# A change to a kernel

A Trainium2 kernel in raw Bass. Each change is traced through the code before it is run; then its result is given, and at the end why.

## The inputs

From the reference program:

~~~python
D_MODEL = 1024
BATCH = 1
SEQ = 256
DEPTH = 2
DEC_BATCH = 8
DEC_SEQ = 4
PAST_LEN = 2048
PAGE_SIZE = 128
N_MIXERS = 2
N_GLA_LAYERS = (DEPTH + 1) // 2
N_MLSTM_LAYERS = DEPTH // 2
N_DENSE_LAYERS = (DEPTH + 1) // 2
N_MOE_LAYERS = DEPTH // 2
QK_W = D_MODEL // 2
V_W = D_MODEL
GLA_HEADS = 4
GLA_DK = QK_W // GLA_HEADS
GLA_DV = V_W // GLA_HEADS
GLA_RANK = 16
GLA_TAU = 16.0
GLA_IN = 2 * QK_W + 2 * V_W + GLA_RANK
MLSTM_HEADS = 8
MLSTM_DK = QK_W // MLSTM_HEADS
MLSTM_DV = V_W // MLSTM_HEADS
GATE_CAP = 15.0
FORGET_BIAS = 3.0
MLSTM_IN = 2 * QK_W + 2 * V_W + 2 * MLSTM_HEADS
CHUNK = 64
D_FF = 2816
N_EXPERTS = 8
TOP_K = 2
D_FF_EXPERT = 3584
EPS = 1e-6
F32 = jnp.float32
kernel_name = 'gla_mlstm_hybrid_moe_decode_step'
~~~

The reference program's inputs, by name, type and shape:

~~~text
x_prompt: float32 [1, 256, 1024]
x_sample: float32 [8, 4, 1024]
state_gla_S: float32 [1, 8, 4, 128, 256]
state_mlstm_C: float32 [1, 8, 8, 64, 128]
state_mlstm_n: float32 [1, 8, 8, 64]
state_mlstm_m: float32 [1, 8, 8]
norm_mix: float32 [2, 1024]
norm_ffn: float32 [2, 1024]
norm_final: float32 [1024]
gla_w_in: float32 [1, 1024, 3088]
gla_w_a2: float32 [1, 16, 512]
gla_b_a: float32 [1, 512]
gla_g_norm: float32 [1, 4, 256]
gla_w_out: float32 [1, 1024, 1024]
mlstm_w_in: float32 [1, 1024, 3088]
mlstm_b_gate: float32 [1, 16]
mlstm_g_norm: float32 [1, 8, 128]
mlstm_w_out: float32 [1, 1024, 1024]
ffn_w_gu: float32 [1, 1024, 5632]
ffn_w_down: float32 [1, 2816, 1024]
moe_w_router: float32 [1, 1024, 8]
moe_b_router: float32 [1, 8]
moe_w_gu: float32 [1, 8, 1024, 7168]
moe_w_down: float32 [1, 8, 3584, 1024]
~~~

## The kernel

This version passes the check below. Parts that the changes do not touch are left out, as marked.

~~~python
from contextlib import ExitStack
import concourse.bass as bass
from concourse import mybir
F32 = mybir.dt.float32
F32R = mybir.dt.float32r
I32 = mybir.dt.int32
U32 = mybir.dt.uint32
ALU = mybir.AluOpType
ACT = mybir.ActivationFunctionType
AX_X = mybir.AxisListType.X
P = 128
D = 1024
KT = D // P
NP_, NB, NS = 256, 8, 4
NSM = NB * NS
T = NP_ + NSM
L = 128
NC = NP_ // L
TT = 3
TS = [(0, P), (P, P), (NP_, NSM)]
# ... lines 21 to 29 left out
CAP = 96
MORE = 5
ITEMS = NE + MORE + 1
SLOT = 2048
COLS = SLOT // KT
# ... lines 35 to 52 left out
STACK = 3 * NSM
# ... lines 54 to 56 left out
def bank_plan():
# ... lines 58 to 126 left out
        for tt in range(2):
# ... lines 128 to 158 left out
            for h in range(MH):
                if h == 3:
                    use("L1r7", 7)
                use(f"L1nb{h}", (0, 5, 3)[h % 3])
            for m in range(8):
                use(f"L1w{m}", 3 + m % 5)
        if layer == 0:
            use("Fss", 3)
            for f in range(FFT):
                base = 0 if (f % 2 == 0) else 4
                use(f"Fg{f}", base)
                use(f"Fu{f}", base + 1)
            for m in range(8):
                use(f"Fw{m}", [2, 3, 6, 7][m % 4])
    use("Mlog", 2)
    for kt in range(KT):
        use(f"Mx{kt}", kt % 2)
    use("Mrank", 0)
    use("Mga0", 1)
    use("Mga1", 3)
    use("Mgt", 7)
    return uses, turns
GB, UB, YB, TB, MB = (0, 1), (2, 3), (4, 5), 6, 7
LAST = ((GB[0], 0), (GB[1], 0), (UB[0], 0), (UB[1], 0), (TB, 0), (MB, 1))
GAB = (GB[1], UB[1])
GATE_ROW = 32
LOW_ROW = 32
LOOP_TURNS = {0: 4, 1: 4, 2: 4, 3: 4, 4: 1, 5: 1, 6: STEPS, 7: 1}
ROWS = T + CAP
MANY = 4096
def trunk_kernel(nc, ins, outs):
    uses, static_turns = bank_plan()
    (y_p, y_s, S_p, C_p, n_p, m_p, S_s, C_s, n_s, m_s) = outs
    h_rows = nc.dram_tensor("h_rows", [ROWS, D], F32, kind="Internal").ap()
    x_rows = nc.dram_tensor("x_rows", [ROWS, D], F32, kind="Internal").ap()
    with ExitStack() as ctx:
        def sb(name, shape, dt=F32):
            return ctx.enter_context(nc.sbuf_tensor(name, shape, dt))
        def sem(name):
            return ctx.enter_context(nc.semaphore(name))
        with nc.sbuf_tensor("ring", [P, RING * SLOT], F32) as ring:
            pass
        ring_lo = sb("ring_lo", [P, RING * SLOT], F32R)
        xT = sb("xT", [P, KT, T])
        with nc.sbuf_tensor("hT_split", [P, KT * T], F32R) as hT_split:
            pass
        hT = sb("hT", [P, KT, T])
        rbc = sb("rbc", [P, 2, T])
        psum = [ctx.enter_context(nc.psum_tensor(f"bank{b}", [P, 512], F32)) for b in range(8)]
        ident = sb("ident", [P, P])
        ones = sb("ones", [P, P])
        before = sb("before", [P, P])
# ... lines 211 to 219 left out
        slot_no = sb("slot_no", [P, CAP])
# ... lines 221 to 266 left out
        tab_pos = sb("tab_pos", [P, ITEMS * TT])
# ... lines 268 to 345 left out
        def es(name, shape, dt=F32):
            return expert_mem.enter_context(nc.sbuf_tensor(name, shape, dt))
        w_hi = es("w_hi", [P, SPLIT, SLOT], F32R)
        w_lo = es("w_lo", [P, SPLIT, SLOT], F32R)
        xg_hi = es("xg_hi", [P, KT, CAP], F32R)
        xg_lo = es("xg_lo", [P, KT, CAP], F32R)
        aT_hi = [es("aT_hi", [P, 4, CAP], F32R)[:, :, :]]
        aT_lo = [es("aT_lo", [P, 4, CAP], F32R)[:, :, :]]
        for n, a in enumerate((aT_hi, aT_lo)):
            at = 3 * WIDE + n * 4 * CAP
            a.append(hT_split[:, at:at + 4 * CAP].rearrange("p (f c) -> p f c", f=4))
        h_tok = es("h_tok", [P, TT, D])
        x_acc = es("x_acc", [P, TT, D])
        hT_flat = hT[0:CAP, :, :].rearrange("p k t -> p (k t)")
        sg = hT_flat[:, 0:2 * WIDE].rearrange("p (a n) -> p a n", a=2)
        act = hT_flat[:, 2 * WIDE:3 * WIDE]
        ye_hi = es("ye_hi", [CAP, D], F32R)
        ye_lo = es("ye_lo", [CAP, D], F32R)
        selT = es("selT", [CAP, TT * P], F32R)
        sel = es("sel", [P, TT, CAP])
        gate_token = es("gate_token", [P, TT, 2])
        slot_gate = es("slot_gate", [CAP, 1])
        gate_next = es("gate_next", [CAP, 1])
        pad_row = es("pad_row", [CAP, 1])
# ... lines 370 to 375 stand in the diff
        par_loaded = sem("par_loaded")
        small_loaded = sem("small_loaded")
        late_loaded = sem("late_loaded")
        x_loaded = sem("x_loaded")
        p_zero = sem("p_zero")
        qz_zero = sem("qz_zero")
        slot_loaded = [sem(f"slot_loaded{s}") for s in range(RING)]
        fhi_ready = sem("fhi_ready")
        flo_ready = sem("flo_ready")
        mlo_ready = sem("mlo_ready")
        qhi_first = sem("qhi_first")
        qlo_first = sem("qlo_first")
        hhi_ready = sem("hhi_ready")
        hlo_ready = sem("hlo_ready")
        ffa_ready = sem("ffa_ready")
        whi_ready = sem("whi_ready")
        wlo_ready = sem("wlo_ready")
        hi_ready = sem("hi_ready")
        split_used = sem("split_used")
        part_used = sem("part_used")
        bank_full = [sem(f"bank_full{b}") for b in range(8)]
        bank_free = [sem(f"bank_free{b}") for b in range(8)]
# ... lines 398 to 410 left out
        qg_ready = sem("qg_ready")
        kend_ready = sem("kend_ready")
        S_loaded = [sem(f"S_loaded{b}") for b in range(NB)]
        S_stored = sem("S_stored")
        S_last = sem("S_last")
        kb_ready = sem("kb_ready")
        kx_ready = sem("kx_ready")
        rowx_stacked = sem("rowx_stacked")
        v3hi_ready = sem("v3hi_ready")
        k3hi_ready = sem("k3hi_ready")
        k3_ready = sem("k3_ready")
        qm_ready = sem("qm_ready")
        own_done = sem("own_done")
        osq_ready = sem("osq_ready")
        mean_ready = sem("mean_ready")
        rowx_ready = sem("rowx_ready")
        f_ready = sem("f_ready")
        decay_parts_ready = sem("decay_parts_ready")
        weight_parts_ready = sem("weight_parts_ready")
        og_ready = sem("og_ready")
        thi_ready = sem("thi_ready")
# ... lines 432 to 437 stand in the diff
        outlo_ready = sem("outlo_ready")
        tanh_ready = sem("tanh_ready")
        fabs_ready = sem("fabs_ready")
        fln_ready = sem("fln_ready")
        mexpo_ready = sem("mexpo_ready")
        mexp_ready = sem("mexp_ready")
        q_half = sem("q_half")
        dmp_ready = sem("dmp_ready")
        dexp_ready = sem("dexp_ready")
        qw_ready = sem("qw_ready")
        norm_ready = sem("norm_ready")
        n_new_ready = sem("n_new_ready")
        prompt_S_stored = sem("prompt_S_stored")
        prompt_C_stored = sem("prompt_C_stored")
        small_stored = sem("small_stored")
        pad_zero = sem("pad_zero")
        tok_cleared = sem("tok_cleared")
        w_rt_scaled = sem("w_rt_scaled")
        g_loaded = sem("g_loaded")
        hg_ready = sem("hg_ready")
# ... lines 458 to 479 left out
        last_ready = sem("last_ready")
# ... lines 481 to 504 left out
        def full(name):
            b, k = uses[name]
            return bank_full[b], k + 1
        def copied(name):
            b, k = uses[name]
            return bank_free[b], k + 1
        def loop_full(b, k, i):
            return bank_full[b], i * LOOP_TURNS[b] + (static_turns[b] + k + 1)
        def loop_before(b, k, i):
            return bank_free[b], i * LOOP_TURNS[b] + (static_turns[b] + k)
# ... lines 515 to 539 left out
        QUARTER = SLOT // 4
# ... lines 541 to 565 left out
        def split_free(eng, j, i):
            if j == SPLIT - 1:
                eng.wait_ge(bank_full[YB[1]], i + static_turns[YB[1]])
# ... lines 569 to 571 left out
            else:
                kind, nth, x = expert_order[j - SPLIT]
                if kind != "d" and x == 1:
                    eng.wait_ge(*loop_full((GB if kind == "g" else UB)[nth % 2], nth // 2, i))
# ... lines 576 to 585 left out
        def turned_hi(ac, nth, i):
            ac.wait_ge(*loop_full(TB, nth, i))
            ac.activation(aT_hi[nth % 2], psum[TB][:, 0:4 * CAP].rearrange("p (f c) -> p f c", f=4), ACT.Copy).then_inc(hi_ready, 1)
        block = ctx.enter_context(nc.Block())
        @block.sync
        def _(sp):
            def small(dst, src, done=small_loaded):
                sp.dma_start(dst, src, allow_slow_non_contiguous=True).then_inc(done, 16)
            small(par_rows[0:16, :], ins["norm_mix"].rearrange("l (t p) -> (l t) p", p=P), par_loaded)
            small(par_rows[16:32, :], ins["norm_ffn"].rearrange("l (t p) -> (l t) p", p=P), par_loaded)
            small(par_rows[32:36, :], ins["gla_b_a"].rearrange("l (t p) -> (l t) p", p=P), par_loaded)
            small(par_rows[36:44, :], ins["gla_g_norm"].rearrange("l h (t p) -> (l h t) p", p=P), par_loaded)
            small(par_rows[44:52, :], ins["mlstm_g_norm"].rearrange("l h p -> (l h) p"), par_loaded)
            for i, (src, _) in enumerate(static_loads):
                dst, s = slot(i)
                if i == 3:
                    small(w_lr[:, :, :], ins["gla_w_in"][0, :, 3072:3088].rearrange("(t p) n -> p t n", p=P))
                    small(w_a2[:, :], ins["gla_w_a2"][0])
                    small(w_rt[:, :, :], ins["moe_w_router"][0].rearrange("(t p) n -> p t n", p=P))
                    small(b_rt[:, :], ins["moe_b_router"].broadcast_to([P, NE]))
                    small(g_final[:, :], ins["norm_final"].rearrange("(a n) -> a n", a=1).broadcast_to([P, D]))
                    small(b_i[:, :], ins["mlstm_b_gate"][0, 0:MH].rearrange("(h a) -> h a", a=1))
                    small(b_f[GATE_ROW:GATE_ROW + MH, :], ins["mlstm_b_gate"][0, MH:2 * MH].rearrange("(h a) -> h a", a=1))
                    small(m_chunk[:, 0, NC:NC + NB], ins["state_mlstm_m"][0].rearrange("b h -> h b"))
# ... lines 610 to 613 left out
                if 4 <= i < 8:
                    a, g = divmod(i - 4, 2)
                    small(w_gate[:, a, g, :, :], ins["mlstm_w_in"][0, a * 4 * P:(a + 1) * 4 * P, 3072 + g * MH:3072 + (g + 1) * MH]
                          .rearrange("(t p) n -> p t n", p=P), late_loaded)
                if 8 <= i < 16:
                    a, j = divmod(i - 8, 4)
                    small(n_sm[64 * a:64 * a + 64, j, :], ins["state_mlstm_n"][0].rearrange("b (j a) k -> a j k b", a=2)[a, j], late_loaded)
            w_gu, w_dn = ins["moe_w_gu"][0], ins["moe_w_down"][0]
            def load(e, j):
                kind, nth, x = expert_order[j]
                dst, s = expert_slot(j)
                if kind == "d":
                    r = nth * WIDE + x * 2 * P
                    src = w_dn[bass.ds(e, 1), r:r + 2 * P, :].rearrange("e (t p) n -> p (e t) n", p=P)
                else:
                    c = nth * WIDE + (FE if kind == "u" else 0)
                    src = w_gu[bass.ds(e, 1), x * HALF * P:(x + 1) * HALF * P, c:c + WIDE].rearrange("e (t p) n -> p (e t) n", p=P)
# ... lines 631 to 651 left out
            n_items = sp.value_load(tab_i[0:1, 15:16], min_val=NE, max_val=NE + MORE)
            with sp.Fori(NE - 1, n_items) as i:
                e = sp.value_load(tab_i[0:1, bass.ds(i, 1)], min_val=0, max_val=NE - 1)
                load_pass(i, e)
                following = sp.value_load(tab_i[0:1, bass.ds(i + 1, 1)], min_val=0, max_val=NE - 1)
                load_first(i, following)
            for n in range(2 * (TT - 1)):
                tt, half = divmod(n + 2, 2)
                t0, m = TS[tt]
                cols = slice(half * 512, (half + 1) * 512)
                dst = y_p[0, t0:t0 + m, cols] if tt < 2 else y_s.rearrange("b t d -> (b t) d")[:, cols]
                sp.wait_ge(out_ready, n + 1)
                sp.dma_start(dst, x_acc[0:m, tt, cols]).then_inc(out_stored, 16)
        @block.gpsimd
        def _(gp):
# ... lines 667 to 674 left out
            c(gp.memset(ident[:, :], 0.0))
            keep(ident[:, :], ALU.not_equal, [[-1, P]], 1, fill=1.0)
# ... lines 677 to 699 left out
            small = {"allow_small_or_imprecise_dtypes": True}
            c(gp.iota(slot_no[:, :], [[1, CAP]], int(BIG), 0, **small))
            c(gp.iota(expert_no[:, :], [[1, NE]], 0, 0, **small))
            c(gp.iota(cand_e[:, :, :], [[0, 2], [1, NE]], 0, 0, **small))
            c(gp.iota(cand_skip[:, :, :], [[CAP, 2], [0, NE]], CAP, 0, **small))
            c(gp.iota(more_no[:, :], [[1, MORE]], 1, 0, **small))
            c(gp.memset(tab_pos[:, :], 0.0))
# ... lines 707 to 812 left out
            gp.iota(gate_token[:, :, 1:2], [[P, TT], [0, 1]], -MANY, 1, **small).then_inc(tok_ready, 1)
            gp.iota(pad_row[:, :], [[0, 1]], T, 1, **small).then_inc(tok_ready, 1)
            gp.memset(turn_mark[:, :], 0.0).then_inc(marked, 1)
            gp.iota(row_now[:, :], [[0, 1]], T, 1).then_inc(tok_ready, 1)
            gp.wait_ge(tok_ready, 3)
            gp.wait_ge(scattered, 16)
            def token_rows(dram, sbuf, done, back=False):
                for tt, (t0, n) in enumerate(TS):
                    a, b = dram[t0:t0 + n, :], sbuf[0:n, tt, :]
# ... lines 822 to 832 left out
            pos3 = tab_pos[:, :].rearrange("p (i t) -> p t i", t=TT)
# ... lines 834 to 847 left out
                table_step(gp.tensor_tensor(picked[:, :, :, 0:n], picked[:, :, :, 0:n], picked[:, :, :, n:2 * n], ALU.add))
            def last_sum(out, v):
                return gp.tensor_tensor(out, picked[:, v, :, 0], picked[:, v, :, 1], ALU.add)
            last_sum(pos3[:, :, NE:NE + MORE], slice(1, 1 + TT))
            last_sum(gate3[:, :, NE:NE + MORE], slice(1 + TT, n_values))
            table_step(last_sum(tab_f[:, NE:NE + MORE], 0))
            gp.tensor_copy(tab_i[:, 0:15], tab_f[:, 0:15]).then_inc(table_ready, 1)
            gp.wait_ge(rows_zero, 16)
            gp.wait_ge(rows_stored, 96)
            n_items = gp.value_load(tab_i[0:1, 15:16], min_val=NE, max_val=NE + MORE)
            with gp.Fori(0, n_items) as i:
                gp.wait_ge(*loop_before(MB, 0, i))
                for b in YB:
                    gp.wait_ge(bank_free[b], i + (static_turns[b] + 1))
                gp.wait_ge(marked, i * 2 + 1)
                gp.tensor_tensor(turn_mark[:, :], pad_row[0:1, :], pad_row[0:1, :], ALU.add).then_inc(marked, 1)
                gp.indirect_dma_start(x_rows[:, :], bass.IndirectOffsetOnAxis(ap=row_now[:, :], axis=0), ye, None,
                                      compute_op=ALU.add).then_inc(scattered, 16)
                gp.wait_ge(*loop_before(MB, 1, i))
                gp.wait_ge(marked, i * 2 + 2)
# ... lines 868 to 873 stand in the diff
            token_rows(x_rows, x_acc, x_back, back=True)
        @block.tensor
        def _(pe):
            taken = [0]
            def begin(name):
                b, k = uses[name]
                if k:
                    pe.wait_ge(bank_free[b], k)
                return psum[b]
            def end(mm, name):
                mm.then_inc(bank_full[uses[name][0]], 1)
            pe.wait_ge(const_ready, N_FIRST)
            bk = begin("x0")
            for n in range(11):
                pe.matmul(bk[:, 0:P], ones[:, :], ident[:, :], start=True, stop=True)
            pe.wait_ge(par_loaded, 16 * 5)
            bk = begin("par")
            end(pe.transpose(bk[:, 0:52], par_rows[:, :], ident[0:52, 0:52]), "par")
            pe.wait_ge(x_loaded, 48)
            for kt in range(KT):
                bk = begin(f"x{kt}")
                for tt, (t0, n) in enumerate(TS):
                    mm = pe.transpose(bk[:, t0:t0 + n], xtok[0:n, tt, kt * P:(kt + 1) * P], ident[0:n, 0:n])
# ... lines 897 to 917 left out
            def three(out, w_hi_, w_lo_, x_hi, x_lo, first, last):
                pe.matmul(out, w_hi_, x_hi, start=first, stop=False, skip_group_check=True)
                pe.matmul(out, w_hi_, x_lo, start=False, stop=False, skip_group_check=True)
                return pe.matmul(out, w_lo_, x_hi, start=False, stop=last, skip_group_check=True)
# ... lines 922 to 929 left out
            def first_tile():
# ... lines 931 to 934 left out
                for kt in range(KT):
                    pe.wait_ge(qhi_first, kt // 2 + 1)
                    pe.wait_ge(hlo_ready, kt + 1)
                    pe.matmul(bk[:, 0:T], hi[:, kt, 0:P], mh_hi[:, kt, :], start=(kt == 0), stop=False, skip_group_check=True)
                    pe.matmul(bk[:, 0:T], hi[:, kt, 0:P], mh_lo[:, kt, :], start=False, stop=False, skip_group_check=True)
                sums = begin("L0ss")
                for q in range(4):
                    pe.wait_ge(qlo_first, q + 1)
                    for kt in (2 * q, 2 * q + 1):
                        mm = pe.matmul(bk[:, 0:T], lo[:, kt, 0:P], mh_hi[:, kt, :], start=False, stop=(kt == KT - 1), skip_group_check=True)
# ... lines 945 to 964 left out
            def value_tokens(l, s):
                for a in range(2):
                    pe.wait_ge(*copied(f"{l}vt{2 * s + a}"))
                for tt in range(TT):
                    t0, n = TS[tt][0], P if tt < 2 else STACK
                    name = f"{l}v{s}{tt}"
                    bk = begin(name)
                    for a in range(2):
                        mm = pe.transpose(bk[0:n, a * P:(a + 1) * P], vT[(2 * s + a) % 4][:, t0:t0 + n], ident[:, :])
# ... lines 974 to 1027 left out
            def token_tile(kt):
                pe.wait_ge(*copied(f"L1w{kt}"))
                bk = begin(f"Mx{kt}")
                for tt, (t0, n) in enumerate(TS):
                    mm = pe.transpose(bk[0:n, tt * P:(tt + 1) * P], xT[:, kt, t0:t0 + n], ident[:, :])
# ... lines 1033 to 1036 left out
                bk = psum[uses["Mlog"][0]]
                for tt, (t0, n) in enumerate(TS):
                    mm = pe.matmul(bk[0:n, tt * NE:(tt + 1) * NE], xT[:, kt, t0:t0 + n], w_rt[:, kt, :],
                                   start=(kt == 0 and tt == 0), stop=(kt == KT - 1), skip_group_check=True)
# ... lines 1041 to 1060 left out
            for tt, (t0, n) in enumerate(TS):
# ... lines 1062 to 1064 left out
                for h in range(GH):
                    if tt < 2:
                        mm = pe.transpose(bk[0:n, h * P:(h + 1) * P], kend[:, h, t0:t0 + n], ident[:, :])
                    else:
                        mm = pe.transpose(bk[0:STACK, h * P:(h + 1) * P], kx[:, h, :], ident[:, :])
# ... lines 1070 to 1072 left out
            for tt, (t0, n) in enumerate(TS):
# ... lines 1074 to 1076 left out
                for h in range(GH):
                    mm = pe.matmul(bk[0:n, h * n:(h + 1) * n], k0[:, h, t0:t0 + n], q0[:, h, t0:t0 + n], start=True, stop=True)
# ... lines 1079 to 1101 left out
            def update_sample1(p):
                pe.wait_ge(kb_ready, NB + p + 1)
                bk = begin(f"L1us{p}")
                for g in range(MH):
                    mm = pe.matmul(bk[:, g // 2 * MDV:(g // 2 + 1) * MDV], kb1[:, p % 2, g * P:(g + 1) * P],
                                   v3_all[:, g * MDV:(g + 1) * MDV], start=(g == 0), stop=(g == MH - 1), skip_group_check=True)
                end(mm, f"L1us{p}")
            def own_part(tt, n, scores, names, done=False):
                per = 8 // len(names)
                for half, name in enumerate(names):
                    bk = begin(name)
                    for m in range(per):
                        g = per * half + m
                        mm = pe.matmul(bk[:, m * n:(m + 1) * n], v_tok[0:n, tt, g * P:(g + 1) * P], scores(g),
                                       start=(m == 0), stop=done, skip_group_check=True)
# ... lines 1117 to 1119 left out
            def state_part(l, c, state, query):
                pe.wait_ge(*copied(f"{l}up{c - 1}a"))
                pe.wait_ge(*copied(f"{l}up{c - 1}b"))
                for half, x in enumerate("ab"):
                    name = f"{l}o{c}{x}"
                    bk = psum[uses[name][0]]
                    for m in range(4):
                        g = 4 * half + m
                        mm = pe.matmul(bk[:, m * L:(m + 1) * L], state(g), query(g), start=False, stop=True, skip_group_check=True)
# ... lines 1129 to 1148 left out
            for b in range(NB):
                pe.wait_ge(S_loaded[b], 16)
                for h in range(GH):
                    mm = pe.matmul(inter[h * NSM:(h + 1) * NSM, 0:GDV], qm0[:, b, h, :], Ss[b][:, h, :],
                                   start=(b == 0), stop=(b == NB - 1), skip_group_check=True)
# ... lines 1154 to 1159 left out
            by_half_head = psum[uses["L0o2"][0]][:, 0:8 * NSM].rearrange("p (h a t) -> p a h t", h=GH, a=2)
            for a in range(2):
                mm = pe.matmul(by_half_head[:, a], o_tok0[:, a * P:(a + 1) * P], ident[:, :],
                               start=False, stop=True, skip_group_check=True)
# ... lines 1164 to 1232 left out
            def row_tokens():
# ... lines 1234 to 1236 left out
                for tt, (t0, n) in enumerate(TS):
                    for a, r in enumerate((2, 7)):
                        c = (2 * tt + a) * MH
                        if tt < 2:
                            mm = pe.transpose(bk[0:n, c:c + MH], rows[:, r, t0:t0 + n], ident[0:MH, 0:MH])
                        else:
                            mm = pe.transpose(bk[0:STACK, c:c + MH], rowx[:, a, :], ident[0:MH, 0:MH])
# ... lines 1244 to 1248 left out
            def key_tokens(tt):
                t0, n = TS[tt]
# ... lines 1251 to 1254 left out
                for j in range(4):
                    if tt < 2:
                        mm = pe.transpose(bk[0:n, j * P:(j + 1) * P], k1[:, j, t0:t0 + n], ident[:, :])
                    else:
                        mm = pe.transpose(bk[0:STACK, j * P:(j + 1) * P], kx[:, j, :], ident[:, :])
                end(mm, f"L1kt{tt}")
            def decay(tt, part, g0, per):
                t0, n = TS[tt]
                bk = begin(f"L1db{tt}{part}")
                pe.wait_ge(decay_parts_ready, 1)
                for h in range(per):
                    mm = pe.matmul(bk[0:n, h * n:(h + 1) * n], head_row[:, g0 + h, 0:n], row_parts[:, t0:t0 + n], start=True, stop=True)
                end(mm, f"L1db{tt}{part}")
            def scores(tt, part, g0, per):
                t0, n = TS[tt]
                bk = begin(f"L1sc{tt}{part}")
                for g in range(g0, g0 + per):
                    mm = pe.matmul(bk[0:n, (g - g0) * n:(g - g0 + 1) * n], k1[:, g // 2, t0:t0 + n], qz[:, g, t0:t0 + n], start=True, stop=True)
                end(mm, f"L1sc{tt}{part}")
            def norm_steps(js):
                bk = psum[uses["L1nu"][0]]
# ... lines 1276 to 1311 left out
            den = psum[uses["L1den"][0]]
            def den_own(tt, t0, n, Pm):
                for g in range(MH):
                    pe.matmul(den[0:MH, t0:t0 + n], head_col[0:n, g, :], Pm[:, g, :], start=(tt == 0 and g == 0),
                              stop=False, skip_group_check=True)
            def inter1():
                pe.wait_ge(norm_ready, 1)
                for g in range(MH):
                    pe.matmul(den[0:MH, L:2 * L], n_cols[:, 1, g, :], qwz[:, g, L:2 * L],
                              start=False, stop=True, skip_group_check=True)
# ... lines 1322 to 1339 left out
            def own_samples():
# ... lines 1341 to 1344 left out
                for g in range(MH):
                    mm = pe.matmul(den[0:MH, NP_:T], head_col[:, g, :], qn[:, g, :], start=False, stop=True, skip_group_check=True)
# ... lines 1347 to 1349 left out
                end(pe.transpose(bk[0:4 * (NB + 1), 0:P], n_all[:, :, :].rearrange("p b j -> p (b j)"), ident[:, :]), "L1nt")
# ... lines 1351 to 1355 left out
            for b in range(NB):
                pe.wait_ge(S_loaded[b], 16 + 32)
                for j in range(4):
                    r = j % 2 * 2 * NSM
                    mm = pe.matmul(inter[r:r + 2 * NSM, j // 2 * MDV:(j // 2 + 1) * MDV], qm1[:, b, 2 * j:2 * j + 2, :], Cs[b][:, j, :],
                                   start=(b == 0 and j < 2), stop=(b == NB - 1), skip_group_check=True)
# ... lines 1362 to 1367 left out
            for a in range(2):
                mm = pe.matmul(psum[uses["L1o2"][0]][:, a * P:(a + 1) * P], o_tok1[:, a * P:(a + 1) * P],
                               ident[:, :], start=False, stop=True, skip_group_check=True)
# ... lines 1371 to 1396 left out
            pe.matmul(bk[:, 0:TT * NE], before[:, :], chosen[:, :, :], start=True, stop=False, skip_group_check=True)
            for s in range(TT):
                n = TT - s
                mm = pe.matmul(bk[:, (s + 1) * NE:(TT + 1) * NE].rearrange("p (a e) -> p a e", a=n), ones[:, :],
                               chosen[:, s, :].unsqueeze(1).broadcast_to([P, n, NE]), start=False, stop=(s == TT - 1),
                               skip_group_check=True)
            end(mm, "Mrank")
            for n in range(2):
                pe.matmul(psum[uses["Mga1"][0]][:, 0:T], ones[:, :], going[:, :], start=True, stop=True)
            def gather(bank_of):
                for half in range(2):
                    b = bank_of(half)
                    for m in range(4):
                        kt = 4 * half + m
                        for tt in range(TT):
                            mm = pe.matmul(psum[b][:, m * CAP:(m + 1) * CAP], h_tok[:, tt, kt * P:(kt + 1) * P], sel[:, tt, :],
                                           start=(tt == 0), stop=(tt == TT - 1))
                    mm.then_inc(bank_full[b], 1)
            def first_bank(half):
                begin(f"Mga{half}")
                return uses[f"Mga{half}"][0]
            pe.wait_ge(h_scaled, TT)
            pe.wait_ge(sel_ready, 1)
            gather(first_bank)
            def item_rows(out):
                for tt in range(TT):
                    mm = pe.matmul(out[0:CAP, 0:2], sel[:, tt, :], gate_token[:, tt, :], start=(tt == 0), stop=(tt == TT - 1))
                return mm
            pe.wait_ge(gates_ready, 1)
            end(item_rows(begin("Mgt")), "Mgt")
            pe.wait_ge(items_ready, 1)
            n_items = pe.value_load(tab_i[0:1, 15:16], min_val=NE, max_val=NE + MORE)
            def scatter(n, i):
                half, tt = divmod(n, TT)
                b, k = LAST[n]
# ... lines 1432 to 1439 stand in the diff
                    pe.wait_ge(bank_free[b], i + (static_turns[b] + 1))
            pe.wait_ge(pad_zero, 2)
            with pe.Fori(0, n_items) as i:
                def parts(kind, nth, x):
                    at = expert_at[kind, nth, x]
                    pe.wait_ge(wlo_ready, i * PER + (at + 1))
                    k = 2 if kind == "d" else HALF
                    return [w[:, at % SPLIT, :].rearrange("p (k n) -> p k n", k=k) for w in (w_hi, w_lo)]
                def project(kind, nth):
                    b = (GB if kind == "g" else UB)[nth % 2]
                    pe.wait_ge(*loop_before(b, nth // 2, i))
                    for x in range(2):
                        hi, lo = parts(kind, nth, x)
                        for m in range(HALF):
                            kt = x * HALF + m
                            mm = three(psum[b][0:CAP, :], xg_hi[:, kt, :], xg_lo[:, kt, :], hi[:, m, :], lo[:, m, :],
                                       kt == 0, kt == KT - 1)
                        mm.then_inc(*((split_used, 1) if x == 0 else (bank_full[b], 1)))
                def turn_act(nth):
                    pe.wait_ge(*loop_before(UB[nth % 2], nth // 2 + 1, i))
                    pe.wait_ge(*loop_before(TB, nth, i))
                    for f in range(4):
                        mm = pe.transpose(psum[TB][:, f * CAP:(f + 1) * CAP], act[:, f * P:(f + 1) * P], ident[0:CAP, 0:CAP])
                    mm.then_inc(bank_full[TB], 1)
                def down(nth, xs=(0, 1)):
                    pe.wait_ge(*loop_before(TB, nth + 1, i))
                    if nth == 0:
                        output_read(i)
                    for x in xs:
                        hi, lo = parts("d", nth, x)
                        for half in range(2):
                            c = slice(half * 512, (half + 1) * 512)
                            for m in range(2):
                                f = 2 * x + m
                                end_ = nth == STEPS - 1 and f == 3
                                mm = three(psum[YB[half]][0:CAP, :], aT_hi[nth % 2][:, f, :], aT_lo[nth % 2][:, f, :], hi[:, m, c], lo[:, m, c],
                                           nth == 0 and f == 0, end_)
                            if end_:
                                mm.then_inc(bank_full[YB[half]], 1)
                        if not end_:
                            mm.then_inc(split_used, 1)
                def next_tokens(i):
                    pe.wait_ge(gathered, i * 16 + 16)
                    for half in range(2):
                        b = GAB[half]
                        pe.wait_ge(*loop_before(b, 3, i))
                        for m in range(4):
                            kt = 4 * half + m
                            mm = pe.transpose(psum[b][:, m * CAP:(m + 1) * CAP], xg_tok[:, kt * P:(kt + 1) * P], ident[0:CAP, 0:CAP])
                        mm.then_inc(bank_full[b], 1)
                for b in GAB:
                    pe.wait_ge(*loop_before(b, 0, i))
                project("g", 0)
                project("u", 0)
                for nth in range(1, STEPS):
                    project("g", nth)
                    turn_act(nth - 1)
                    if nth == 3:
                        pe.wait_ge(sel_ready, i + 2)
                        pe.wait_ge(*loop_before(MB, 0, i))
                        item_rows(psum[MB]).then_inc(bank_full[MB], 1)
                    project("u", nth)
                    if nth < STEPS - 1:
                        down(nth - 1)
                next_tokens(i)
                down(STEPS - 2, (0,))
                turn_act(STEPS - 1)
# ... lines 1507 to 1517 stand in the diff
        def _(ac):
            chain = [0]
            def step(ins_):
                chain[0] += 1
                ins_.then_inc(a_chain, 1)
                ac.wait_ge(a_chain, chain[0])
            def take(name):
                b, k = uses[name]
                ac.wait_ge(bank_full[b], k + 1)
                return psum[b]
            def free(ins_, name):
                ins_.then_inc(bank_free[uses[name][0]], 1)
            one, zero = one_col[:, 0:1], one_col[:, 1:2]
            for tt in range(2):
                ac.dma_start(xtok[:, tt, :], ins["x_prompt"][0, tt * P:(tt + 1) * P, :]).then_inc(x_loaded, 16)
            ac.dma_start(xtok[0:NSM, 2, :], ins["x_sample"].rearrange("b t d -> (b t) d")).then_inc(x_loaded, 16)
            def square(kt):
                ac.activation(hT[:, kt, :], xT[:, kt, :], ACT.Square, bias=zero).then_inc(sq_ready, 1)
            def norm(i, name, source, readers, dst, late=1, between=(), inside={}):
                if readers:
# ... lines 1538 to 1596 left out
            def values(l, after):
                for s in range(D // COLS):
                    cols = slice(s * COLS, (s + 1) * COLS)
                    for tt in range(2):
                        name = f"{l}v{s}{tt}"
                        free(ac.activation(v_tok[:, tt, cols], take(name)[:, 0:COLS], ACT.Copy), name)
                    bk = take(f"{l}v{s}2")
                    ac.activation(v_tok[0:NSM, 2, cols], bk[0:NSM, 0:COLS], ACT.Copy)
                    ac.activation(v3[:, cols], bk[0:STACK, 0:COLS], ACT.Copy).then_inc(v3hi_ready, 1)
# ... lines 1606 to 1632 left out
            def first_quarter(q):
                raw, hi, _ = split_parts(0, 0)
                cols = slice(q * QUARTER, (q + 1) * QUARTER)
                ac.wait_ge(slot_loaded[0], 16)
                ac.activation(hi[:, cols], raw[:, cols], ACT.Copy).then_inc(qhi_first, 1)
# ... lines 1638 to 1644 left out
            for kt in range(KT):
# ... lines 1646 to 1649 left out
                ac.activation(hT[:, kt, :], xT[:, kt, :] if kt in (0, 3) else psum[kt][:, 0:T], ACT.Square, bias=zero).then_inc(sq_ready, 1)
# ... lines 1651 to 1744 left out
            def decay_exp(tt):
                n = TS[tt][1]
# ... lines 1747 to 1797 left out
            for kt in range(KT):
# ... lines 1799 to 1801 left out
                cols = slice(kt * P, (kt + 1) * P)
                ac.activation(x_acc[:, 0:2, cols], bk[:, 0:2 * P].rearrange("p (a b) -> p a b", a=2), ACT.Copy)
                free(ac.activation(x_acc[0:NSM, 2, cols], bk[0:NSM, 2 * P:3 * P], ACT.Copy), f"Mx{kt}")
                if kt in (KT - 3, KT - 1):
                    part, cols = (0, slice(0, (kt + 1) * P)) if kt < KT - 1 else (1, slice((KT - 2) * P, D))
                    ac.wait_ge(*copied(f"Mx{kt}"))
                    ac.wait_ge(*copied(f"Mx{kt - 1}"))
                    for tt, (t0, n) in enumerate(TS):
                        ac.activation(squares[0:n, tt, cols], x_acc[0:n, tt, cols], ACT.Square, bias=zero[0:n],
# ... lines 1811 to 1815 left out
            for tt, (t0, n) in enumerate(TS):
# ... lines 1817 to 1828 left out
            n_items = ac.value_load(tab_i[0:1, 15:16], min_val=NE, max_val=NE + MORE)
            def read_output(i, out):
                ac.wait_ge(scattered, i * 16 + 16)
                for half in range(2):
                    b = YB[half]
                    ac.wait_ge(bank_full[b], i + static_turns[b])
                    ac.wait_ge(*loop_before(b, 0, i))
                    yield b, ac.activation(out[:, half * 512:(half + 1) * 512], psum[b][0:CAP, :], ACT.Copy, scale=slot_gate[:, 0:1])
            def next_hi(i):
                for half in range(2):
                    ac.wait_ge(*loop_full(GAB[half], 3, i))
                    ac.activation(xg_hi[:, 4 * half:4 * half + 4, :],
                                  psum[GAB[half]][:, 0:4 * CAP].rearrange("p (k c) -> p k c", k=4), ACT.Copy).then_inc(hi_ready, 1)
            ac.wait_ge(pad_zero, 2)
            with ac.Fori(0, n_items) as i:
                for j in range(1, PER):
                    weight_hi(j, i)
                    due = expert_order[j - SPLIT] if j >= SPLIT else None
                    if j == SPLIT - 1:
                        for b, ins_ in read_output(i, ye):
                            ins_.then_inc(bank_free[b], 1)
# ... lines 1850 to 1852 left out
                    if due and due[0] == "g" and due[2] == 1:
                        t = due[1]
                        b = GB[t % 2]
                        ac.wait_ge(*loop_full(b, t // 2, i))
                        ac.wait_ge(*loop_before(UB[t % 2], t // 2, i))
                        ac.activation(sg[:, t % 2, :], psum[b][0:CAP, :], ACT.Silu, bias=zero[0:CAP]).then_inc(bank_free[b], 1)
# ... lines 1859 to 1861 left out
            for b, ins_ in read_output(n_items, ye_hi):
                ins_.then_inc(ye_hi_ready, 1)
            step(ac.activation(st[:, 5, :], par[:, 0:TT], ACT.Abs_reciprocal_sqrt, bias=zero))
            for i, (b, k) in enumerate(LAST):
                half, tt = divmod(i, TT)
                n, cols = TS[tt][1], slice(half * 512, (half + 1) * 512)
                ac.wait_ge(*loop_before(b, k + 1, n_items))
                ac.activation(h_tok[0:n, tt, cols], x_acc[0:n, tt, cols], ACT.Square, bias=zero[0:n], scale=D ** -0.5,
# ... lines 1870 to 1883 left out
        def _(ve):
            chain = [0]
            def step(ins_):
                chain[0] += 1
                ins_.then_inc(v_chain, 1)
                ve.wait_ge(v_chain, chain[0])
            def take(name):
                b, k = uses[name]
                ve.wait_ge(bank_full[b], k + 1)
                return psum[b]
            def free(ins_, name):
                ins_.then_inc(bank_free[uses[name][0]], 1)
# ... lines 1896 to 1945 left out
            def values_lo(l, n_before, s):
# ... lines 1947 to 1949 left out
                free(ve.tensor_tensor(v, psum[uses[name][0]][NSM:2 * NSM, 0:COLS], v.bitcast(F32), ALU.subtract), name)
# ... lines 1951 to 1990 left out
            for q in range(4):
                cols = slice(q * QUARTER, (q + 1) * QUARTER)
                ve.wait_ge(qhi_first, q + 1)
                ve.tensor_tensor(lo[:, cols], raw[:, cols], hi[:, cols].bitcast(F32), ALU.subtract).then_inc(qlo_first, 1)
            def turned_rows(kts):
                for kt in kts:
                    ve.wait_ge(sq_ready, kt + 1)
                    free(ve.tensor_copy(xT[:, kt, :], psum[kt][:, 0:T]), f"x{kt}")
# ... lines 1999 to 2078 left out
            for tt in range(TT):
                n = TS[tt][1]
# ... lines 2081 to 2128 left out
            ve.tensor_copy(m_chunk[:, 2, 0:1], rows[:, 2, 0:1]).then_inc(bank_free[uses["L0ns"][0]], 1)
# ... lines 2130 to 2211 left out
            def both(out, x, y, op):
                for t0, t1_, c0, n in ((0, NP_, 0, NC), (NP_, T, NC, NB)):
                    w = (t1_ - t0) // n
                    ins_ = ve.tensor_tensor(rows[:, out, t0:t1_].rearrange("p (c t) -> p c t", c=n),
                                            rows[:, x, t0:t1_].rearrange("p (c t) -> p c t", c=n),
# ... lines 2217 to 2269 left out
            def decay_rows(tt):
                n = TS[tt][1]
# ... lines 2272 to 2280 left out
            def decay_mask(tt):
                n = TS[tt][1]
# ... lines 2283 to 2285 left out
            def decay_scores(tt):
                n = TS[tt][1]
# ... lines 2288 to 2374 left out
            def clear_rows(h):
                if h == 5:
                    ve.memset(selT[:, :].bitcast(F32), 0.0).then_inc(pad_zero, 1)
# ... lines 2378 to 2392 left out
            def token_gain(kt):
                ve.wait_ge(*copied(f"Mx{kt}"))
                cols = slice(kt * P, (kt + 1) * P)
                ve.tensor_tensor(h_tok[:, 0:2, cols], x_acc[:, 0:2, cols], g_ffn[:, cols].unsqueeze(1).broadcast_to([P, 2, P]), ALU.mult)
                ve.tensor_tensor(h_tok[0:NSM, 2, cols], x_acc[0:NSM, 2, cols], g_ffn[0:NSM, cols], ALU.mult).then_inc(hg_ready, 1)
# ... lines 2398 to 2413 left out
            for tt, (t0, n) in enumerate(TS):
# ... lines 2415 to 2428 left out
            step(ve.tensor_tensor(oh1[:, :, :], e_no, spread(top_f[:, :, 0:1]), ALU.is_equal))
            step(ve.tensor_tensor(oh2[:, :, :], e_no, spread(top_f[:, :, 1:2]), ALU.is_equal))
# ... lines 2431 to 2433 left out
            pos3 = tab_pos[:, :].rearrange("p (i t) -> p t i", t=TT)
            stt(pos3[:, :, 0:NE], bk[:, 0:TT * NE].rearrange("p (t e) -> p t e", t=TT), BIG, chosen[:, :, :], ALU.add, ALU.mult)
            free_step(ve.tensor_copy(count[:, :], bk[:, TT * NE:(TT + 1) * NE]), "Mrank")
            def select(at, ready):
                for tt in range(TT):
                    ins_ = ve.tensor_scalar(sel[:, tt, :], slot_no[:, :], tab_pos[:, at(tt)], None, ALU.is_equal)
# ... lines 2440 to 2464 left out
            ve.tensor_tensor(pick[:, :, :], o16.unsqueeze(1).broadcast_to([P, MORE, 2 * NE]),
                             more_no[:, :].unsqueeze(2).broadcast_to([P, MORE, 2 * NE]), ALU.is_equal).then_inc(pick_ready, 1)
# ... lines 2467 to 2476 left out
            def next_rows(bk):
                ve.tensor_copy(gate_next[:, :], bk[0:CAP, 0:1])
# ... lines 2479 to 2481 left out
            n_items = ve.value_load(tab_i[0:1, 15:16], min_val=NE, max_val=NE + MORE)
            def add_piece(n, i):
                half, tt = divmod(n, TT)
                b, k = LAST[n]
                m = TS[tt][1]
                ve.wait_ge(*loop_full(b, k, i))
                o = x_acc[0:m, tt, half * 512:(half + 1) * 512]
                ve.tensor_tensor(o, o, psum[b][0:m, :], ALU.add).then_inc(bank_free[b], 1)
            def output_lo(half):
                b = YB[half]
                cols = slice(half * 512, (half + 1) * 512)
                ve.wait_ge(ye_hi_ready, half + 1)
                stt(ye_lo[:, cols], psum[b][0:CAP, :], slot_gate[:, 0:1], ye_hi[:, cols].bitcast(F32), ALU.mult, ALU.subtract)\
                    .then_inc(ye_lo_ready, 1)
            def turned_lo(nth, i):
                ve.wait_ge(hi_ready, i * HI_TURNS + (2 + nth + 1 + (2 if nth == STEPS - 1 else 0)))
                ve.tensor_tensor(aT_lo[nth % 2], psum[TB][:, 0:4 * CAP].rearrange("p (f c) -> p f c", f=4),
                                 aT_hi[nth % 2].bitcast(F32), ALU.subtract).then_inc(bank_free[TB], 1)
            with ve.Fori(0, n_items) as i:
                for j in range(1, PER):
                    due = expert_order[j - SPLIT] if j >= SPLIT else None
                    if due and due[0] == "u" and due[2] == 1:
                        t = due[1]
                        b = UB[t % 2]
                        ve.wait_ge(*loop_before(GB[t % 2], t // 2 + 1, i))
                        ve.wait_ge(*loop_full(b, t // 2, i))
                        ve.tensor_tensor(act[:, :], sg[:, t % 2, :], psum[b][0:CAP, :], ALU.mult).then_inc(bank_free[b], 1)
                    weight_lo(j, i)
                    if due and due[0] == "g" and due[2] == 1 and due[1]:
                        turned_lo(due[1] - 1, i)
                    if due == ("g", 1, 0):
                        ve.wait_ge(table_ready, 1)
                        ve.tensor_copy(gate_token[:, :, 0:1], tab_gate[:, bass.ds(i * TT + TT, TT)].unsqueeze(2))
                        select(lambda tt: bass.ds(i * TT + (TT + tt), 1), sel_ready)
                    if due == ("g", 4, 0):
                        ve.wait_ge(*loop_full(MB, 0, i))
                        ve.wait_ge(scattered, i * 16 + 32)
                        ve.tensor_copy(slot_gate[:, :], gate_next[:, :])
                        ve.tensor_copy(row_now[:, :], row_next[:, :]).then_inc(row_taken, 1)
                        ve.wait_ge(row_taken, i + 1)
                        next_rows(psum[MB]).then_inc(bank_free[MB], 1)
                    if due == ("u", STEPS - 1, 1):
                        turned_lo(STEPS - 1, i)
                        for half in range(2):
# ... lines 2526 to 2537 stand in the diff
                add_piece(n, n_items)
            ve.wait_ge(fsq_ready, TT + 1)
            ve.tensor_tensor(x_acc[:, 0, :], x_acc[:, 0, :], g_final[:, :], ALU.mult).then_inc(g_applied, 1)
            ve.wait_ge(fsq_ready, 2 * TT)
            stt(st[:, 4, :], st[:, 0, :], EPS, st[:, 1, :], ALU.add, ALU.add).then_inc(fmean_ready, 1)
            ve.wait_ge(fmean_ready, 1)
            ve.wait_ge(finv_ready, 1)
            polish(st[:, 4, :], st[:, 5, :], st[:, 3, :], lambda ins_: ins_.then_inc(fr_ready, 1))
            ve.wait_ge(fr_ready, 1)
            for tt in range(1, TT):
                for half in range(2):
                    n, cols = TS[tt][1], slice(half * 512, (half + 1) * 512)
                    stt(x_acc[0:n, tt, cols], x_acc[0:n, tt, cols], st[0:n, 5, tt:tt + 1], g_final[0:n, cols], ALU.mult, ALU.mult)\
                        .then_inc(out_ready, 1)
_INS = ["x_prompt", "x_sample", "state_gla_S", "state_mlstm_C", "state_mlstm_n", "state_mlstm_m",
        "norm_mix", "norm_ffn", "norm_final", "gla_w_in", "gla_w_a2", "gla_b_a", "gla_g_norm", "gla_w_out",
        "mlstm_w_in", "mlstm_b_gate", "mlstm_g_norm", "mlstm_w_out", "ffn_w_gu", "ffn_w_down",
        "moe_w_router", "moe_b_router", "moe_w_gu", "moe_w_down"]
_OUTS = [(1, NP_, D), (NB, NS, D), (1, 1, GH, P, GDV), (1, 1, MH, 64, MDV), (1, 1, MH, 64), (1, 1, MH),
         (1, NB, GH, P, GDV), (1, NB, MH, 64, MDV), (1, NB, MH, 64), (1, NB, MH)]
# ... lines 2558 to 2573 left out
~~~

## The check

Each version is built for the chip and then run in the instruction-level simulator with its race detector on. The run must end, and the outputs must be finite and agree with the reference within bounds. A version can fail by a data race, a semaphore race, a deadlock, NaN or inf, wrong values, a read of memory that it has not written, or a refusal by the build. The simulator fills memory that was never written with NaN and refuses most reads of bytes that still belong to an earlier tile.

## Change 1, to the kernel above

~~~diff
--- before.py
+++ after.py
@@ -370,6 +370,7 @@
         row_next = es("row_next", [CAP, 1], U32)
         row_now = es("row_now", [CAP, 1], U32)
         turn_mark = es("turn_mark", [1, 1])
+        token_no = sel[0:CAP, :, :].rearrange("p a c -> p (a c)")
         xT_flat = xT[0:CAP, :, :].rearrange("p k t -> p (k t)")
         xg_tok, ye = xT_flat[:, 0:D], xT_flat[:, D:2 * D]
         const_ready = sem("const_ready")
@@ -432,6 +433,7 @@
         tlo_ready = sem("tlo_ready")
         gatehi_ready = sem("gatehi_ready")
         gatelo_ready = sem("gatelo_ready")
+        numbered = sem("numbered")
         ohi_ready = sem("ohi_ready")
         olo_ready = sem("olo_ready")
         outhi_ready = sem("outhi_ready")
@@ -868,6 +870,7 @@
                 gp.tensor_tensor(turn_mark[:, :], pad_row[0:1, :], pad_row[0:1, :], ALU.add).then_inc(marked, 1)
                 gp.indirect_dma_start(xg_tok, None, h_rows[:, :], bass.IndirectOffsetOnAxis(ap=row_next[:, :], axis=0))\
                     .then_inc(gathered, 16)
+            gp.iota(token_no, [[1, T]], 0, 0, **small).then_inc(numbered, 1)
             gp.wait_ge(scattered, n_items * 16 + 16)
             gp.wait_ge(marked, n_items * 2 + 1)
             gp.tensor_tensor(turn_mark[:, :], pad_row[0:1, :], pad_row[0:1, :], ALU.add).then_inc(marked, 1)
@@ -1432,8 +1435,9 @@
                 pe.wait_ge(ye_lo_ready, half + 1)
                 pe.wait_ge(*loop_before(b, k, i))
                 cols = slice(half * 512, (half + 1) * 512)
-                pe.matmul(psum[b][:, :], selT[:, tt * P:(tt + 1) * P], ye_hi[:, cols], start=True, stop=False, skip_group_check=True)
-                pe.matmul(psum[b][:, :], selT[:, tt * P:(tt + 1) * P], ye_lo[:, cols], start=False, stop=True,
+                t0, m = TS[tt]
+                pe.matmul(psum[b][0:m, :], selT[:, t0:t0 + m], ye_hi[:, cols], start=True, stop=False, skip_group_check=True)
+                pe.matmul(psum[b][0:m, :], selT[:, t0:t0 + m], ye_lo[:, cols], start=False, stop=True,
                           skip_group_check=True).then_inc(bank_full[b], 1)
             def output_read(i):
                 for b in YB:
@@ -1507,11 +1511,6 @@
                 down(STEPS - 2, (1,))
                 down(STEPS - 1)
             pe.wait_ge(last_ready, 1)
-            pe.wait_ge(*loop_before(MB, 0, n_items))
-            for tt in range(TT):
-                mm = pe.transpose(psum[MB][0:CAP, tt * P:(tt + 1) * P], sel[:, tt, :], ident[:, :])
-            mm.then_inc(bank_full[MB], 1)
-            pe.wait_ge(*loop_before(MB, 1, n_items))
             for n in range(6):
                 scatter(n, n_items)
         @block.scalar
@@ -2526,12 +2525,10 @@
                             ve.wait_ge(hi_ready, i * HI_TURNS + (2 + STEPS - 1 + half + 1))
                             tokens_lo(half, psum[GAB[half]]).then_inc(bank_free[GAB[half]], 1)
                 weight_lo(0, i + 1)
-            for tt in range(TT):
-                ins_ = ve.tensor_scalar(sel[:, tt, :], slot_no[:, :], tab_pos[:, bass.ds(n_items * TT + (tt - TT), 1)], None, ALU.is_equal)
-            ins_.then_inc(last_ready, 1)
+            step(ve.tensor_copy(gate_next[:, :], row_now[:, :]))
+            ve.wait_ge(numbered, 1)
+            ve.tensor_scalar(selT[:, 0:T], token_no, gate_next[:, 0:1], None, ALU.is_equal).then_inc(last_ready, 1)
             output_lo(0)
-            ve.wait_ge(*loop_full(MB, 0, n_items))
-            ve.tensor_copy(selT[:, :], psum[MB][0:CAP, 0:TT * P]).then_inc(bank_free[MB], 1)
             output_lo(1)
             ve.wait_ge(x_back, 48)
             for n in range(6):
~~~

### Trace

1. The diff, hunk by hunk.
 - Hunk 1: `token_no`, a view of `sel[0:CAP]` as [96, TT*CAP], is added (SBUF, F32).
 - Hunk 2: a new semaphore `numbered`.
 - Hunk 3: after the GpSimd `Fori`, an iota writes `token_no` and increments `numbered`.
 - Hunk 4: `scatter` takes `selT[:, t0:t0+m]` and writes `psum[b][0:m, :]`.
 - Hunk 5: on TensorE, the wait `loop_before(MB, 0, n_items)`, three transposes into `psum[MB]`, their increment of `bank_full[MB]` and the wait `loop_before(MB, 1, n_items)` go.
 - Hunk 6: on VectorE, the final select into `sel` is replaced by a copy of `row_now` into `gate_next` and an `is_equal` into `selT[:, 0:T]`, which now carries `last_ready`. The wait `loop_full(MB, 0, n_items)` and the copy of `psum[MB]` that increments `bank_free[MB]` go.

2. Shapes. T = 256 + 32 = 288 and TT*CAP = 3*96 = 288, so `token_no` is [96, 288], and the iota pattern `[[1, T]]` has 288 elements. `sel` is contiguous in its free dimensions, so the view is one run of 1152 bytes per partition. `selT` is [96, 384], and columns 0..287 fit. The view adds no memory. Values 0..287 are exact in fp32, and `**small` is defined in the same GpSimd function. Closed.

3. Can the iota overwrite `sel` while TensorE still reads it? In trip i, VectorE's `select` writes `sel` at `due == ("g", 1, 0)` and increments `sel_ready`. TensorE waits `sel_ready, i + 2`, runs `item_rows(psum[MB])` and increments `bank_full[MB]`. VectorE waits `loop_full(MB, 0, i)`, and `next_rows(psum[MB]).then_inc(bank_free[MB], 1)` follows. GpSimd waits `*loop_before(MB, 1, i)` before its gather. With i = n_items-1 that wait covers the last `select` and the last `item_rows`, and the iota follows it on the same queue. The prologue `gather(first_bank)` reads are earlier still on TensorE. Ordered.

4. Does `row_now` hold the last item's rows when VectorE reads it? In trip 0 GpSimd scatters with the padding rows T + slot written by the iota. After `scattered >= 32`, VectorE copies `row_next` (item 0) into `row_now`. In trip 1 item 0's output is scattered, and then item 1 is copied in. After the final trip `row_now` holds item n_items-1, whose output is still in banks 4 and 5. The copy increments `row_taken`, and VectorE waits `row_taken, i + 1`, so the write is complete before the new read. An inner line of `next_rows` is left out, but `row_now` must name a token below 288 or a padding row of 288 or more for the indirect DMA to address `x_rows`. Padding matches no column. Closed.

5. Is `gate_next` free? `slot_gate` was copied from it before `next_rows` rewrote it. The final output uses `slot_gate`, not `gate_next`. The last `next_rows` increments `bank_free[MB]`, on which GpSimd's gather waits. `gathered` then gates `next_tokens`, ScalarE's `next_hi` and VectorE's wait on `hi_ready`. So even that old write is complete before the new copy. The U32 to F32 conversion is exact for these small values.

6. Scalar operand hazard. The Trainium skill's VectorE page warns that a [P,1] value used by the next instruction is read stale without a semaphore. Here `step(...)` increments `v_chain` and waits for it before `gate_next[:, 0:1]` is read. The printed loop contains no `step`, so the Python count continues correctly after it. `numbered >= 1` orders the read of `token_no`. Both SBUF inputs start at partition 0. Closed.

7. The scatter matmuls. For n = 0 the stationary operand is columns 0..127, for n = 1 it is 128..255, and for n = 2 it is 256..287 with m = 32. The output is then [32, 512] fp32, exactly one 2 KiB bank wide. `add_piece` reads `psum[b][0:m, :]`, the same rows. `start=True` on the first matmul and `start=False` on the second cover the same quadrant. `last_ready` follows the new `is_equal`, so `selT` is written before TensorE reads it. `selT` and `ye_hi` keep the F32R dtype. No gap in values appears here.

8. Waits that went with the removed transpose. Bank 7 is MB, and `LOOP_TURNS[7]` is 1. Write s for `static_turns[7]`. Question: does anything still depend on the removed pair of increments? `LAST` is unchanged by the diff, and its entry n = 5 is `(MB, 1)`.
 - Trip 0: `loop_before(MB, 0, 0)` asks for s. `item_rows` makes `bank_full[7]` s+1, and `next_rows` makes `bank_free[7]` s+1.
 - Middle trip, i = 4: `bank_free[7]` enters at s+4 and leaves at s+5.
 - Last trip, for instance n_items = 8, i = 7: it leaves at s+8, in general s + n_items.
 - Before the change: the transposes raised `bank_full[7]` to s + n_items + 1, and VectorE's copy raised `bank_free[7]` to s + n_items + 1. Use k = 1 in `LAST` then matched.
 - After the change: both stay at s + n_items.

9. `scatter(5, n_items)` on TensorE. `divmod(5, 3)` gives half 1, tt 2, and `b, k = LAST[n]` gives b = 7, k = 1. The line `pe.wait_ge(*loop_before(b, k, i))` asks for `bank_free[7] >= n_items*1 + s + 1`. With n_items = 8 that is s+9 while the semaphore holds s+8. The other side is `add_piece(5, n_items)`. It waits `loop_full(7, 1, n_items)`, which is `bank_full[7] >= n_items + s + 2`, and only then increments `bank_free[7]`. `bank_full[7]` is at s + n_items. TensorE waits for VectorE's release, and VectorE waits for TensorE's matmul.

10. Could another increment fill the gap? Scatters 0 to 4 use banks 0, 1, 2, 3 and 6 with k = 0, and their pieces release those banks only. `output_lo` increments `ye_lo_ready`, and ScalarE's final `read_output` increments `ye_hi_ready`. ScalarE's later wait `loop_before(b, k + 1, n_items)` for bank 7 asks for n_items + s + 2 and is stuck too. Even one stray increment of `bank_free[7]` would leave `add_piece(5)` two short on `bank_full[7]`. The cycle stands.

11. Weighing. The reuse of `sel` by the iota is the riskiest access, and GpSimd's last `loop_before(MB, 1, i)` orders it. The new comparison and the narrower matmuls are sound on the printed lines. The removed bank 7 turn leaves `LAST` one turn too high, so for every n_items TensorE stops at the sixth scatter and VectorE at the sixth addition. No race or wrong value is met before it. The forecast is a deadlock in the final scatter.

Verdict before the run: it deadlocks (chance of passing: 3 in 100).

### Result

The version deadlocked.

~~~text
DeadlockException: Deadlock detected!
simulate(): machine quiescent with 15 timeline(s) still parked — deadlock:
  Core 0: DVE waits for PE, PE waits for DVE.
  The program has branches, so an instruction said to be still to come may never run.
  Core 0: DVE is stuck at I-9315 (TensorTensor, kernel.py:2488): bank_full7 (Sem134) is 39 and must be >= 41. PE I-6593 (Matmult, kernel.py:1440) would add 1, but comes 1 instruction after I-6592, where PE is stuck.
  Core 0: PE is stuck at
~~~

## Trying a fix

Steps 8 to 10 found it: DVE in `add_piece(5, n_items)` sees `bank_full7` at 39 and needs 41, supplied by PE's stuck scatter. PE's part of the message is cut. `LAST` must give bank 7 turn 0; one entry serves all three users.

~~~diff
--- before.py
+++ after.py
@@ -180,5 +180,5 @@
     return uses, turns
 GB, UB, YB, TB, MB = (0, 1), (2, 3), (4, 5), 6, 7
-LAST = ((GB[0], 0), (GB[1], 0), (UB[0], 0), (UB[1], 0), (TB, 0), (MB, 1))
+LAST = ((GB[0], 0), (GB[1], 0), (UB[0], 0), (UB[1], 0), (TB, 0), (MB, 0))
 GAB = (GB[1], UB[1])
 GATE_ROW = 32
~~~

With s for `static_turns[7]`, TensorE now waits for s + n_items, which the last `next_rows` supplies. Its matmul then gives the one more that `add_piece` needs, and the release satisfies ScalarE. That release also shows the old rows in bank 7 were read. No memory is added. The remaining risk is a fault that the deadlock hid, in the new comparison or the narrower matmuls; the printed waits order both, so a pass is likely. Chance of passing: 92 in 100.

The patched version passed the check.

The run confirms that the bank 7 turn was the fault the check met; the patched version was not run on a chip. The patch cures it and gives up nothing: the iota, the comparison and the narrower matmuls stay, though no run tested them singly. In the try, "needs 41, supplied by PE's stuck scatter" is wrong: from 39 that scatter reaches only 40, so the target had to fall too. The try's "That release also shows the old rows in bank 7 were read" follows the release by `add_piece`, which comes after the new matmul; it is the last `next_rows` release, for which TensorE waits before that matmul, that shows it.

## Why change 1 failed

The deciding rule comes from the code: a wait target computed from a turn index must be one that the increments really made can reach without the waiting instruction's own help, and it must still count every increment that the wait is there to cover. Before the change, the transposes and the copy out of `psum[MB]` made the turn that `LAST` counted. A chip would hang too, by the same semaphore counts (not run); the Trainium skill's page on debugging hangs names unsatisfiable semaphore waits as a cause.

The trace in hindsight. The forecast was right, by the true cause. Steps 8 and 9 decided it.

Step 10 is false in "would leave `add_piece(5)` two short on `bank_full[7]`". A stray `bank_free[7]` increment would let PE issue its matmul, raising `bank_full[7]` to one short of the target.

Step 4's remark on row ranges and step 5's on the old `gate_next` write lean on left-out lines of `next_rows`. The patched version keeps the iota over `sel`, the comparison and the narrower matmuls, so the result settles for the simulator that together they pass the check; it settles nothing about them on a chip.

To carry over. When a change removes a bank's use that raised its full and free semaphores, recount every later wait on that bank, including turn indices held in a constant table such as `LAST` that the diff does not touch.
